# A change to a kernel

A Trainium2 kernel in Tile for eight cores. Each change is traced through the code before it is run; then its result is given, and at the end why.

## The reference

~~~python
import math
import jax, jax.numpy as jnp
from jax import lax
import numpy as np
D_MODEL = 1024
BATCH = 1
SEQ = 1024
DEPTH = 1
PLE_DIM = 256
N_DIFF_HEADS = 8
DIFF_HEAD_DIM = 64
DIFF_V_DIM = 2 * DIFF_HEAD_DIM
N_RET_HEADS = 4
RET_KEY_DIM = 128
RET_VAL_DIM = 2 * RET_KEY_DIM
D_FF = 4 * D_MODEL
Q_BLOCK = 128
RET_CHUNK = 128
EPS = 1e-6
DIFF_QK_W = N_DIFF_HEADS * 2 * DIFF_HEAD_DIM
DIFF_V_W = N_DIFF_HEADS * DIFF_V_DIM
RET_QK_W = N_RET_HEADS * RET_KEY_DIM
RET_V_W = N_RET_HEADS * RET_VAL_DIM
IN_SPLITS = (DIFF_QK_W, DIFF_QK_W, DIFF_V_W,
             RET_QK_W, RET_QK_W, RET_V_W, RET_V_W,
             D_MODEL, D_MODEL)
D_IN = sum(IN_SPLITS)
kernel_name = "hybrid_diffattn_retention_gated_block"
def rms_norm(x, g):
    xf = x.astype(jnp.float32)
    y = xf * lax.rsqrt(jnp.mean(xf * xf, axis=-1, keepdims=True) + EPS)
    return (y * g.astype(jnp.float32)).astype(x.dtype)
def alibi_slopes(n_heads):
    return 2.0 ** (-8.0 * jnp.arange(1, n_heads + 1, dtype=jnp.float32) / n_heads)
def diff_attention(q, k, v, lam):
    B, S, H, _, d = q.shape
    e = v.shape[-1]
    n_blocks = S // Q_BLOCK
    scale = d ** -0.5
    kpos = jnp.arange(S)
    slopes = alibi_slopes(H)[:, None, None, None]
    def block(i):
        start = i * Q_BLOCK
        qb = lax.dynamic_slice_in_dim(q, start, Q_BLOCK, axis=1)
        s = jnp.einsum('bqhcd,bkhcd->bhcqk', qb, k).astype(jnp.float32) * scale
        qpos = start + jnp.arange(Q_BLOCK)
        dist = (qpos[:, None] - kpos[None, :]).astype(jnp.float32)
        logits = jnp.where(dist >= 0, s - slopes * dist, -jnp.inf)
        probs = jax.nn.softmax(logits, axis=-1)
        a = probs[:, :, 0] - lam * probs[:, :, 1]
        return jnp.einsum('bhqk,bkhe->bqhe', a.astype(v.dtype), v)
    out = lax.map(block, jnp.arange(n_blocks))
    return out.transpose(1, 0, 2, 3, 4).reshape(B, S, H, e)
def retention(q, k, v):
    B, S, H, dk = q.shape
    dv = v.shape[-1]
    C = RET_CHUNK
    n_chunks = S // C
    dt = q.dtype
    log_gamma = jnp.log(1.0 - 2.0 ** (-5.0 - jnp.arange(H, dtype=jnp.float32)))
    pos = jnp.arange(C, dtype=jnp.float32)
    rel = pos[:, None] - pos[None, :]
    decay_intra = jnp.where(rel >= 0, jnp.exp(log_gamma[:, None, None] * rel), 0.0).astype(dt)
    q_decay = jnp.exp(log_gamma[None, :] * (pos[:, None] + 1.0)).astype(dt)
    k_decay = jnp.exp(log_gamma[:, None] * (C - 1.0 - pos[None, :])).astype(dt)
    chunk_decay = jnp.exp(log_gamma * C).astype(dt)
    k = k * (dk ** -0.5)
    to_chunks = lambda t: t.reshape(B, n_chunks, C, H, t.shape[-1]).transpose(1, 0, 2, 3, 4)
    qc, kc, vc = to_chunks(q), to_chunks(k), to_chunks(v)
    def step(R, inp):
        qi, ki, vi = inp
        s = jnp.einsum('bnhk,bmhk->bhnm', qi, ki) * decay_intra
        intra = jnp.einsum('bhnm,bmhv->bnhv', s, vi)
        cross = jnp.einsum('bnhk,bhkv->bnhv', qi, R) * q_decay[None, :, :, None]
        R_new = R * chunk_decay[None, :, None, None] + jnp.einsum('bmhk,bmhv,hm->bhkv', ki, vi, k_decay)
        return R_new, intra + cross
    R0 = jnp.zeros((B, H, dk, dv), dt)
    _, out = lax.scan(step, R0, (qc, kc, vc))
    return out.transpose(1, 0, 2, 3, 4).reshape(B, S, H, dv)
def setup_float32(seed: int = 0) -> dict:
    key = jax.random.key(0)
    ks = jax.random.split(key, 24)
    f32 = jnp.float32
    nrm = lambda k, shape, s: (jax.random.normal(k, shape, f32) * s)
    gain = lambda k, shape: 1.0 + 0.02 * jax.random.normal(k, shape, f32)
    L = DEPTH
    return {
        "x": nrm(ks[0], (BATCH, SEQ, D_MODEL), 1.0),
        "p": nrm(ks[1], (DEPTH, BATCH, SEQ, PLE_DIM), 1.0),
        "g_mix": gain(ks[2], (L, D_MODEL)),
        "w_in": nrm(ks[3], (L, D_MODEL, D_IN), D_MODEL ** -0.5),
        "lam_q1": nrm(ks[4], (L, DIFF_HEAD_DIM), 0.1),
        "lam_k1": nrm(ks[5], (L, DIFF_HEAD_DIM), 0.1),
        "lam_q2": nrm(ks[6], (L, DIFF_HEAD_DIM), 0.1),
        "lam_k2": nrm(ks[7], (L, DIFF_HEAD_DIM), 0.1),
        "g_diff_sub": gain(ks[8], (L, DIFF_V_DIM)),
        "g_ret_sub": gain(ks[9], (L, N_RET_HEADS, RET_VAL_DIM)),
        "w_branch_diff": nrm(ks[10], (L, DIFF_V_W, D_MODEL), DIFF_V_W ** -0.5),
        "w_branch_ret": nrm(ks[11], (L, RET_V_W, D_MODEL), RET_V_W ** -0.5),
        "w_out": nrm(ks[12], (L, D_MODEL, D_MODEL), D_MODEL ** -0.5),
        "g_mlp": gain(ks[13], (L, D_MODEL)),
        "w_ff1": nrm(ks[14], (L, D_MODEL, D_FF), D_MODEL ** -0.5),
        "w_ff2": nrm(ks[15], (L, D_FF, D_MODEL), D_FF ** -0.5),
        "g_ple": gain(ks[16], (L, D_MODEL)),
        "w_ple_gate": nrm(ks[17], (L, D_MODEL, D_MODEL), D_MODEL ** -0.5),
        "w_ple": nrm(ks[18], (L, PLE_DIM, D_MODEL), PLE_DIM ** -0.5),
        "g_final": gain(ks[19], (D_MODEL,)),
    }
def reference_float32(x, p, g_mix, w_in, lam_q1, lam_k1, lam_q2, lam_k2, g_diff_sub, g_ret_sub,
              w_branch_diff, w_branch_ret, w_out, g_mlp, w_ff1, w_ff2, g_ple, w_ple_gate,
              w_ple, g_final):
    B, S, _ = x.shape
    split_idx = list(np.cumsum(IN_SPLITS)[:-1])
    for i in range(DEPTH):
        h = rms_norm(x, g_mix[i])
        proj = h @ w_in[i]
        qa, ka, va, qr, kr, vr, gr, gate_a, gate_r = jnp.split(proj, split_idx, axis=-1)
        lam_init = 0.8 - 0.6 * math.exp(-0.3 * i)
        lam = (jnp.exp(jnp.sum(lam_q1[i] * lam_k1[i]).astype(jnp.float32))
               - jnp.exp(jnp.sum(lam_q2[i] * lam_k2[i]).astype(jnp.float32)) + lam_init)
        qa = qa.reshape(B, S, N_DIFF_HEADS, 2, DIFF_HEAD_DIM)
        ka = ka.reshape(B, S, N_DIFF_HEADS, 2, DIFF_HEAD_DIM)
        va = va.reshape(B, S, N_DIFF_HEADS, DIFF_V_DIM)
        ya = diff_attention(qa, ka, va, lam)
        ya = (rms_norm(ya, g_diff_sub[i]) * (1.0 - lam_init)).reshape(B, S, DIFF_V_W)
        qr = qr.reshape(B, S, N_RET_HEADS, RET_KEY_DIM)
        kr = kr.reshape(B, S, N_RET_HEADS, RET_KEY_DIM)
        vr = vr.reshape(B, S, N_RET_HEADS, RET_VAL_DIM)
        yr = rms_norm(retention(qr, kr, vr), g_ret_sub[i]).reshape(B, S, RET_V_W)
        yr = jax.nn.silu(gr) * yr
        mixed = (jax.nn.sigmoid(gate_a) * (ya @ w_branch_diff[i])
                 + jax.nn.sigmoid(gate_r) * (yr @ w_branch_ret[i]))
        x = x + mixed @ w_out[i]
        h2 = rms_norm(x, g_mlp[i])
        x = x + jnp.square(jax.nn.relu(h2 @ w_ff1[i])) @ w_ff2[i]
        gate_p = jax.nn.sigmoid(rms_norm(x, g_ple[i]) @ w_ple_gate[i])
        x = x + gate_p * (p[i] @ w_ple[i])
    return rms_norm(x, g_final)
_drawn_inputs = setup_float32
def setup_float32(seed=0):
    import zlib
    import numpy as np
    out = dict(_drawn_inputs(seed))
    spreads = {}
    factors = {'g_mix': 2.93,
     'lam_k1': 4.391,
     'lam_q2': 4.605,
     'g_diff_sub': 178.721,
     'g_ret_sub': 75.953,
     'g_mlp': 10.022,
     'g_ple': 200.0,
     'g_final': 22.994,
     'p': 8.0,
     'w_ple_gate': 8.0,
     'w_ple': 8.0}
    for name, (base, spread) in spreads.items():
        noise = np.random.default_rng([zlib.crc32(name.encode()), seed]).standard_normal(out[name].shape)
        drawn = base * np.exp(spread * noise) if base else spread * noise
        out[name] = __import__('jax').numpy.asarray(drawn.astype(out[name].dtype))
    for name, factor in factors.items():
        out[name] = (out[name] * factor).astype(out[name].dtype)
    return out
def setup_inputs():
    return {k: jnp.asarray(v).astype(jnp.bfloat16) for k, v in setup_float32(0).items()}
def reference(**inputs):
    out = reference_float32(**{k: v.astype(jnp.float32) for k, v in inputs.items()})
    return jax.tree.map(lambda v: v.astype(jnp.bfloat16), out)
~~~

## The kernel

This version passes the check below.

~~~python
import numpy as np
from contextlib import ExitStack
import concourse.bass as bass
import concourse.tile as tile
from concourse import mybir
from concourse.libnrt import PhysicalAddress, get_dma_mask_from_physical, logical_to_physical_core_id
F32 = mybir.dt.float32
F16 = mybir.dt.float16
BF16 = mybir.dt.bfloat16
ACT = mybir.ActivationFunctionType
ALU = mybir.AluOpType
GROUPS = [list(range(8))]
EPS = 1e-6
P = 128
NT = 8
def input_shard_spec():
    return {}
def _tables():
    f = np.float64
    ident = np.eye(P, dtype=np.float16)
    q = np.arange(P)[:, None].astype(f)
    u = np.arange(1024)[None, :].astype(f)
    bias = np.zeros((8, P, 1024), np.float16)
    for h in range(8):
        slope = 2.0 ** (-(h + 1))
        dist = q + 896 - u
        bias[h] = np.where(dist >= 0, -slope * dist, -60000.0).astype(np.float16)
    m = np.arange(P).astype(f)
    dm = np.zeros((8, P, P), np.float16)
    cst = np.zeros((8, P, 2), np.float32)
    qd = np.zeros((8, P, P), np.float32)
    for c in range(8):
        g = np.log(1.0 - 2.0 ** (-5.0 - (c // 2)))
        dm[c] = np.where(m[None, :] >= m[:, None], np.exp(-g * (m[:, None] + 1)), 0.0)
        cst[c, :, 0] = np.exp(g * (P - 1 - m))
        cst[c, :, 1] = np.exp(g * P)
        qd[c] = 128 ** -0.5 if c % 2 else np.exp(g * (m + 1))[None, :]
    return ident, bias, dm, cst, qd
def kernel(tc, ins, outs):
    nc = tc.nc
    out = outs[0]
    ident_np, bias_np, dm_np, cst_np, qd_np = _tables()
    ident_d = nc.inline_tensor(ident_np, name="ident_tab")
    bias_d = nc.inline_tensor(bias_np, name="bias_tab")
    dm_d = nc.inline_tensor(dm_np, name="dm_tab")
    cst_d = nc.inline_tensor(cst_np, name="cst_tab")
    qd_d = nc.inline_tensor(qd_np, name="qd_tab")
    pid = nc.sync.partition_id()
    w_in = ins["w_in"]
    with ExitStack() as st:
        const = st.enter_context(tc.sbuf_pool(name="const", bufs=1))
        ring = st.enter_context(tc.sbuf_pool(name="ring", bufs=13))
        small = st.enter_context(tc.sbuf_pool(name="small", bufs=4))
        attn_stack = ExitStack()
        attn = attn_stack.enter_context(tc.sbuf_pool(name="attn", bufs=1))
        ps_stack = ExitStack()
        sps = ps_stack.enter_context(tc.psum_pool(name="sps", bufs=2))
        mm = ps_stack.enter_context(tc.psum_pool(name="mm", bufs=2))
        at = ps_stack.enter_context(tc.psum_pool(name="at", bufs=1))
        def slot(shape, dt=BF16):
            return ring.tile(shape, dt, name="w", tag="w")
        issued = []
        def weights(out, in_):
            if len(issued) > 2:
                nc.sync.value_load(issued[-3][0:1, 0, 0:2].bitcast(mybir.dt.int32))
            nc.sync.dma_start(out=out, in_=in_)
            issued.append(out)
        def load_cols(src):
            r = []
            for j in range(src.shape[1] // 512):
                t = slot([P, NT, 512])
                for k in (0, 4):
                    weights(out=t[:, k:k + 4, :], in_=src[k * P:(k + 4) * P, j * 512:(j + 1) * 512]
                                      .rearrange("(k p) c -> p k c", p=P))
                r.append(t)
            return r
        def w_sec(dst, off):
            nc.sync.dma_start(
                out=dst, in_=w_in[0, :, bass.ds(off, P)].rearrange("(k p) c -> p k c", p=P)
            )
        head = pid // 2
        ident = const.tile([P, P], F16, name="ident")
        xs = [slot([P, 4, 1024]) for _ in range(2)]
        def load_x(t):
            nc.sync.dma_start(out=xs[t // 4][:, t % 4, :], in_=ins["x"][0, t * P:(t + 1) * P, :])
        load_x(0)
        load_x(1)
        nc.sync.dma_start(out=ident[:], in_=ident_d[:, :])
        load_x(2)
        load_x(3)
        grow = const.tile([32, P], BF16, name="grow")
        for j, n in enumerate(("g_mix", "g_mlp", "g_ple", "g_final")):
            src = ins[n][:] if n == "g_final" else ins[n][0, :]
            nc.sync.dma_start(out=grow[j * 8:(j + 1) * 8, :], in_=src.rearrange("(k p) -> k p", p=P))
        wq = slot([P, NT, 384])
        w_sec(wq[:, :, 0:128], pid * 128)
        w_sec(wq[:, :, 128:256], pid * 128 + 1024)
        for t in range(4, 8):
            load_x(t)
        w_sec(wq[:, :, 256:384], pid * 128 + 2048)
        biasT = attn.tile([P, 1024], F16, name="biasT")
        nc.sync.dma_start(out=biasT[:], in_=bias_d[bass.ds(pid, 1), :, :].rearrange("o p f -> p (o f)"))
        lamt = const.tile([P, 4, 64], BF16, name="lamt")
        for j, n in enumerate(("lam_q1", "lam_k1", "lam_q2", "lam_k2")):
            nc.sync.dma_start(out=lamt[:, j, :], in_=ins[n][0, :].partition_broadcast(P))
        wr = slot([P, NT, 128])
        w_sec(wr[:], head * 128 + (pid - head * 2) * 512 + 3072)
        qd = attn.tile([P, P], F32, name="qd")
        nc.sync.dma_start(out=qd[:], in_=qd_d[bass.ds(pid, 1), :, :].rearrange("o p f -> p (o f)"))
        wv = slot([P, NT, 256])
        w_sec(wv[:, :, 0:128], pid * 128 + 4096)
        w_sec(wv[:, :, 128:256], pid * 128 + 5120)
        dmT = attn.tile([P, P], F16, name="dmT")
        nc.sync.dma_start(out=dmT[:], in_=dm_d[bass.ds(pid, 1), :, :].rearrange("o p f -> p (o f)"))
        cst = const.tile([P, 2], F32, name="cst")
        nc.sync.dma_start(out=cst[:], in_=cst_d[bass.ds(pid, 1), :, :].rearrange("o p f -> p (o f)"))
        kdec, cdec = cst[:, 0:1], cst[:, 1:2]
        gcol = const.tile([P, 2], BF16, name="gcol")
        nc.sync.dma_start(
            out=gcol[:, 1:2],
            in_=ins["g_ret_sub"].rearrange("l h v -> (l h v)")[bass.ds(pid * 128, 128)].rearrange("(p o) -> p o", o=1),
        )
        nc.sync.dma_start(out=gcol[:, 0:1], in_=ins["g_diff_sub"][0, :].rearrange("(p o) -> p o", o=1))
        hT = ring.tile([P, 2, NT, 512], F16, name="hT", tag="hT", bufs=1)
        misc = slot([P, 4, 1024])
        xown, pown = misc[:, 2, :], misc[:, 3, 0:256]
        nc.sync.dma_start(out=xown, in_=ins["x"][0, bass.ds(pid * 128, 128), :])
        nc.sync.dma_start(out=pown, in_=ins["p"][0, 0, bass.ds(pid * 128, 128), :])
        wga = load_cols(w_in[0, :, 6144:7168])
        wgr = load_cols(w_in[0, :, 7168:8192])
        wpl = misc[:, 0:2, :]
        nc.sync.dma_start(out=wpl, in_=ins["w_ple"][0, :, :].rearrange("(k p) c -> p k c", p=P))
        wbd = load_cols(ins["w_branch_diff"][0, :, :])
        wbr = load_cols(ins["w_branch_ret"][0, :, :])
        wo = load_cols(ins["w_out"][0, :, :])
        wf1 = load_cols(ins["w_ff1"][0, :, :])
        wf2 = {}
        for b, fh in ((0, 0), (1, 0), (0, 1), (1, 1), (2, 0), (2, 1), (3, 0), (3, 1)):
            t = wf2[b, fh] = slot([P, 16, 256])
            for k in (0, 8):
                r0 = fh * 2048 + k * P
                weights(out=t[:, k:k + 8, :], in_=ins["w_ff2"][0, r0:r0 + 1024, b * 256:(b + 1) * 256]
                                  .rearrange("(k p) c -> p k c", p=P))
        wpg = load_cols(ins["w_ple_gate"][0, :, :])
        nc.scalar.preload_act_table_set("natural_log_exp_and_others")
        G_MLP, G_PLE, G_RET, X3 = 1.0 / 16, 1.0 / 256, 1.0 / 4096, 1.0 / 16
        eps = const.tile([P, 4], F32, name="eps")
        for j, v in enumerate((EPS, EPS * G_MLP ** 2, EPS * G_PLE ** 2, EPS * G_RET ** 2)):
            nc.vector.memset(eps[:, j:j + 1], v)
        mhalf = const.tile([P, 1], F32, name="mhalf")
        nc.vector.memset(mhalf[:], -0.5)
        ones = const.tile([P, P], BF16, name="ones")
        nc.vector.memset(ones[:], 1.0)
        identb = const.tile([P, P], BF16, name="identb")
        nc.vector.tensor_copy(identb[:], ident[:])
        warm = attn.tile([P, 512], BF16, name="warm", tag="gr", bufs=1)
        nc.vector.memset(warm[:], 0.0)
        wps = mm.tile([P, 512], F32, name="wps", tag="mm")
        for _ in range(16):
            nc.tensor.matmul(wps[:], warm[:, 0:128], warm[:], start=True, stop=True)
        gc32 = const.tile([P, 2], F32, name="gc32")
        lprod = const.tile([P, 2, 64], F32, name="lprod")
        lsum = const.tile([P, 2], F32, name="lsum")
        lexp = const.tile([P, 2], F32, name="lexp")
        neglam = const.tile([P, 1], F32, name="neglam")
        gT = const.tile([P, 4, NT], F32, name="gT")
        def rsqrt(r):
            nc.gpsimd.tensor_tensor(r, r, mhalf[:], ALU.pow)
        def rstd_wide(r, ss, n, j=0):
            nc.scalar.activation(r, ss, ACT.Ln, scale=(1.0, G_MLP ** 2, (G_PLE / X3) ** 2, G_RET ** 2)[j] / n, bias=eps[:, j:j + 1])
            return nc.scalar.activation(r, r, ACT.Exp, scale=-0.5)
        qz = attn.tile([P, 2, 1024], F16, name="qz")
        nc.gpsimd.memset(qz[64:128, 0, :], 0.0)
        nc.gpsimd.memset(qz[0:64, 1, :], 0.0)
        kT = attn.tile([P, 1024], F16, name="kT")
        vv = attn.tile([P, NT, P], F16, name="vv")
        qkr = attn.tile([P, 2, 1024], F16, name="qkr")
        qrT, krT = qkr[:, 0, :], qkr[:, 1, :]
        vr = attn.tile([P, NT, P], F16, name="vr")
        def mean_sq(xt, on_dve):
            sq = attn.tile([P, 1024], BF16, name="sq", tag="pe", bufs=4)
            ss = small.tile([P, 1], F32, name="ss")
            if on_dve:
                nc.vector.tensor_tensor_reduce(out=sq[:], in0=xt, in1=xt, scale=1.0 / 1024, scalar=0.0,
                                               op0=ALU.mult, op1=ALU.add, accum_out=ss[:])
            else:
                nc.scalar.activation(sq[:], xt, ACT.Square, scale=1.0 / 32, accum_out=ss[:])
            r = small.tile([P, 1], F32, name="r")
            nc.gpsimd.tensor_scalar(r[:], ss[:], EPS, None, ALU.add)
            rsqrt(r[:])
            return r
        def h_pairs():
            h2 = [attn.tile([P, 2, 1024], F16, name="h", tag="lg", bufs=3) for _ in range(2)]
            return [h2[t // 2][:, t % 2, :] for t in range(4)]
        def scaled(h, c, t, r):
            nc.vector.tensor_scalar(h, xs[c][:, t, :], r[:], None, ALU.mult)
        def gains():
            pg = at.tile([P, 32], BF16, name="pg", tag="pa")
            nc.tensor.transpose(pg[:], grow[:], identb[0:32, 0:32])
            nc.vector.tensor_copy(gT[:], pg[:].rearrange("p (j k) -> p j k", k=NT))
        def turned(c, hs):
            for k2 in range(4):
                pool, tag = ((mm, "mm"), (at, ("pa", "po")[k2 // 2]))[k2 % 2]
                pt = pool.tile([P, 2, 512], F16, name="pt", tag=tag)
                for k in range(2):
                    for t in range(4):
                        nc.tensor.transpose(pt[:, k, t * P:(t + 1) * P],
                                            hs[t][:, (k2 * 2 + k) * P:(k2 * 2 + k + 1) * P], ident[:])
                for k in range(2):
                    kk = k2 * 2 + k
                    if k2 % 2 == 0 or kk == 7:
                        nc.vector.tensor_scalar(hT[:, c, kk, :], pt[:, k, :], gT[:, 0, kk:kk + 1], None, ALU.mult)
                    else:
                        nc.scalar.activation(hT[:, c, kk, :], pt[:, k, :], ACT.Copy, scale=gT[:, 0, kk:kk + 1])
        def projT(w, j, c):
            ps = mm.tile([P, 512], F32, name="ps", tag="mm")
            for k in range(NT):
                nc.tensor.matmul(ps[:], w[:, k, j * P:(j + 1) * P], hT[:, c, k, :],
                                 start=(k == 0), stop=(k == NT - 1))
            return ps
        def proj_q(c):
            cs = slice(c * 512, (c + 1) * 512)
            ps = projT(wq, 0, c)
            nc.scalar.activation(qz[0:64, 0, cs], ps[0:64, :], ACT.Copy, scale=0.125)
            nc.vector.tensor_scalar(qz[64:128, 1, cs], ps[64:128, :], 0.125, None, ALU.mult)
        def proj_k(c):
            ps = projT(wq, 1, c)
            nc.scalar.copy(kT[:, c * 512:(c + 1) * 512], ps[:])
        def proj_v(c):
            ps = mm.tile([P, 4, P], F32, name="ps", tag="mm")
            for t in range(4):
                for k in range(NT):
                    nc.tensor.matmul(ps[:, t, :], hT[:, c, k, t * P:(t + 1) * P], wq[:, k, 256:384],
                                     start=(k == 0), stop=(k == NT - 1))
            nc.vector.tensor_copy(vv[:, c * 4:c * 4 + 4, :], ps[:])
        yaT = attn.tile([P, NT, P], F16, name="yaT")
        def att_scores(i):
            n = (i + 1) * P
            l2 = small.tile([P, 2], F32, name="l2")
            pexp = []
            for c in range(2):
                lg = attn.tile([P, 1024], F32, name="lg", tag="lg", bufs=3)
                last = 3.0e38
                for n0 in range(0, n, 512):
                    n1 = min(n, n0 + 512)
                    sc = sps.tile([P, 512], F32, name="sc", tag="sc")
                    nc.tensor.matmul(sc[:, :n1 - n0], qz[:, c, i * P:(i + 1) * P], kT[:, n0:n1], start=True, stop=True)
                    mx = small.tile([P, 1], F32, name="mx", bufs=6)
                    nc.vector.tensor_tensor_reduce(
                        out=lg[:, n0:n1], in0=sc[:, :n1 - n0], in1=biasT[:, 1024 - n + n0:1024 - n + n1], scale=-1.0,
                        scalar=last, op0=ALU.add, op1=ALU.min, accum_out=mx[:])
                    last = mx[:]
                pe = attn.tile([P, 1024], F16, name="pe", tag="pe", bufs=4)
                nc.scalar.activation(pe[:, :n], lg[:, :n], ACT.Exp, scale=-1.0, bias=mx[:], accum_out=l2[:, c:c + 1])
                pexp.append(pe)
            return pexp, l2
        def att_out(i, pexp, l2):
            n = (i + 1) * P
            rec = small.tile([P, 2], F32, name="rec")
            nc.vector.reciprocal(rec[:], l2[:])
            p0, p1 = pexp
            dg = attn.tile([P, 2, P], F16, name="dg", tag="dg", bufs=2)
            nc.vector.tensor_scalar(dg[:, 0, :], ident[:], rec[:, 0:1], None, ALU.mult)
            nc.vector.tensor_scalar(dg[:, 1, :], ident[:], rec[:, 1:2], neglam[:], ALU.mult, ALU.mult)
            aT = attn.tile([P, NT, P], F16, name="aT", tag="aT", bufs=2)
            for k0 in range(0, i + 1, 4):
                k1 = min(k0 + 4, i + 1)
                pool, tag = ((at, "pa"), (mm, "rt"))[k0 // 4]
                pa = pool.tile([P, 4, P], F32, name="pa", tag=tag)
                for k in range(k0, k1):
                    for c, pe in enumerate((p0, p1)):
                        nc.tensor.matmul(pa[:, k - k0, :], pe[:, k * P:(k + 1) * P], dg[:, c, :], start=(c == 0), stop=(c == 1))
                nc.scalar.copy(aT[:, k0:k1, :], pa[:, 0:k1 - k0, :])
            po = at.tile([P, 2, P], F32, name="po", tag="po")
            for k in range(i + 1):
                nc.tensor.matmul(po[:, 0, :], vv[:, k, :], aT[:, k, :], start=(k == 0), stop=(k == i))
            sq2 = attn.tile([P, P], BF16, name="sq2", tag="sq2", bufs=2)
            nc.scalar.activation(sq2[:], po[:, 0, :], ACT.Square)
            nc.tensor.matmul(po[:, 1, :], ones[:], sq2[:], start=True, stop=True)
            rb = attn.tile([P, P], F32, name="rb", tag="rb", bufs=2)
            rstd_wide(rb[:], po[:, 1, :], 128)
            nc.vector.scalar_tensor_tensor(yaT[:, i, :], po[:, 0, :], gc32[:, 0:1], rb[:], ALU.mult, ALU.mult)
        pend = []
        def attention(i):
            if i < NT:
                pend.append((i, *att_scores(i)))
            if i == NT or len(pend) > 1:
                att_out(*pend.pop(0))
        msg = attn.tile([P, NT, 192], F32, name="msg")
        yrT, ssr = msg[:, :, 0:64].bitcast(F16), msg[:, :, 64:192]
        R = attn.tile([P, NT, P], F32, name="R")
        def sigmoid(ps):
            e = attn.tile([P, 512], F32, name="e", tag="e", bufs=2)
            nc.scalar.activation(e[:], ps, ACT.Exp, scale=-1.0)
            nc.vector.tensor_scalar(e[:], e[:], 1.0e30, 1.0, ALU.min, ALU.add)
            nc.scalar.activation(e[:], e[:], ACT.Ln)
            return e
        def proj_ret(c):
            cs = slice(c * 512, (c + 1) * 512)
            ps = mm.tile([P, 4, P], F32, name="ps", tag="mm")
            for t in range(4):
                for k in range(NT):
                    nc.tensor.matmul(ps[:, t, :], hT[:, c, k, t * P:(t + 1) * P], wv[:, k, 0:128],
                                     start=(k == 0), stop=(k == NT - 1))
            nc.scalar.copy(vr[:, c * 4:c * 4 + 4, :], ps[:])
            ps = projT(wv, 1, c)
            gr = attn.tile([P, 512], F16, name="gr", tag="gr", bufs=1)
            nc.vector.tensor_scalar(gr[:], ps[:], gc32[:, 1:2], None, ALU.mult)
            e = sigmoid(ps[:])
            nc.scalar.activation(e[:], e[:], ACT.Exp, scale=-1.0)
            nc.vector.tensor_tensor(sil[:, cs], gr[:], e[:], ALU.mult)
        def proj_qk():
            mine = attn.tile([P, 1024], F16, name="mine", tag="mine", bufs=1)
            peer = attn.tile([P, 1024], F16, name="peer", tag="peer", bufs=1)
            for c in range(2):
                ps = projT(wr, 0, c)
                nc.vector.tensor_tensor(mine[:, c * 512:(c + 1) * 512].rearrange("p (j r) -> p j r", j=4),
                                        ps[:].rearrange("p (j r) -> p j r", j=4),
                                        qd[:].unsqueeze(1).broadcast_to([P, 4, P]), ALU.mult)
            with tc.collective(replica_groups=GROUPS, shared_outs=[peer[:]], sems=1, stream="pair") as cc:
                for arm in tc.SwitchCoreId([mybir.EngineType.Pool], n=256):
                    rank = arm.logical % 8
                    me, to = (logical_to_physical_core_id(arm.logical - rank + q, arm.node_id_4, trn_type="TRN2")
                              for q in (rank, rank ^ 1))
                    addr = PhysicalAddress.from_phys(to, node_id=arm.node_id_4)
                    cc.remote_dma(peer[:], mine[:], remote_sem=cc.sems[0], pid=addr.pnc, routing_id=addr.rid,
                                  dma_engine_mask=get_dma_mask_from_physical(me, to))
                    cc.wait_inc(cc.sems[0], bin(get_dma_mask_from_physical(to, me)).count("1"), acquire=[peer[:]])
            me = nc.gpsimd.partition_id()
            nc.gpsimd.tensor_copy(qkr[:, bass.ds(me % 2, 1), :], mine[:].unsqueeze(1))
            nc.gpsimd.tensor_copy(qkr[:, bass.ds(1 - me % 2, 1), :], peer[:].unsqueeze(1))
        def retention(c):
            ps = mm.tile([P, 4, P], F32, name="ps", tag="rt")
            pk = mm.tile([P, 4, P], F16, name="pk", tag="rt")
            for j in range(4):
                cs = slice((c * 4 + j) * P, (c * 4 + j + 1) * P)
                nc.tensor.matmul(ps[:, j, :], krT[:, cs], qrT[:, cs], start=True, stop=True)
            for j in range(4):
                cs = slice((c * 4 + j) * P, (c * 4 + j + 1) * P)
                nc.tensor.transpose(pk[:, j, :], krT[:, cs], ident[:])
            s16 = attn.tile([P, 4, P], F16, name="s16", tag="s16", bufs=2)
            nc.vector.tensor_tensor(s16[:], ps[:], dmT[:].unsqueeze(1).broadcast_to([P, 4, P]), ALU.mult)
            kd = attn.tile([P, 4, P], F16, name="kd", tag="kd", bufs=2)
            nc.scalar.activation(kd[:], pk[:], ACT.Copy, scale=kdec)
            pr = mm.tile([P, 4, P], F32, name="pr", tag="rt")
            for j in range(4):
                nc.tensor.matmul(pr[:, j, :], kd[:, j, :], vr[:, c * 4 + j, :], start=True, stop=True)
            for j in range(4):
                i = c * 4 + j
                if i == NT - 1:
                    break
                if i == 0:
                    nc.vector.tensor_copy(R[:, 1, :], pr[:, 0, :])
                else:
                    nc.vector.scalar_tensor_tensor(R[:, i + 1, :], R[:, i, :], cdec, pr[:, j, :], ALU.mult, ALU.add)
            rs = slice(c * 4 + 1, min(c * 4 + 5, NT))
            nc.vector.tensor_copy(R16[:, rs, :], R[:, rs, :])
            po = mm.tile([P, 4, P], F32, name="po", tag="rt")
            for j in range(4):
                i = c * 4 + j
                cs = slice(i * P, (i + 1) * P)
                nc.tensor.matmul(po[:, j, :], vr[:, i, :], s16[:, j, :], start=True, stop=(i == 0))
                if i > 0:
                    nc.tensor.matmul(po[:, j, :], R16[:, i, :], qrT[:, cs], start=False, stop=True)
            c4 = slice(c * 4, c * 4 + 4)
            sq4 = attn.tile([P, 4, P], BF16, name="sq4", tag="sq4", bufs=1)
            nc.scalar.activation(sq4[:], po[:], ACT.Square)
            nc.vector.tensor_tensor(yrT[:, c4, :], po[:], sil[:, c * 512:(c + 1) * 512].rearrange("p (j r) -> p j r", j=4), ALU.mult)
            p2 = mm.tile([P, 4, P], F32, name="p2", tag="rt")
            nc.tensor.matmul(p2[:], ones[:], sq4[:], start=True, stop=True)
            nc.scalar.copy(ssr[:, c4, :], p2[:])
        def a2a(*pairs):
            with tc.collective(replica_groups=GROUPS, shared_outs=[d[:] for d, _ in pairs], sems=len(pairs)) as cc:
                for sem, (dst, src) in zip(cc.sems, pairs):
                    inc = cc.remote_dma_broadcast_einops(dst[:], src[:], remote_sem=sem, rearrange="R p S f -> S p R f")
                    cc.wait_inc(sem, inc, acquire=[dst[:]])
        xT = const.tile([P, NT, P], BF16, name="xT")
        hown = attn.tile([P, NT, P], F16, name="hown")
        pT = attn.tile([P, 2, P], F16, name="pT")
        xg = const.tile([P, NT, P], F16, name="xg")
        def own_rows():
            pt = mm.tile([P, NT, P], BF16, name="ptx", tag="rt")
            for k in range(NT):
                nc.tensor.transpose(pt[:, k, :], xown[:, k * P:(k + 1) * P], identb[:])
            nc.vector.tensor_copy(xT[:], pt[:])
            me = nc.gpsimd.partition_id()
            nc.gpsimd.tensor_copy(hown[:].unsqueeze(1), hT[:, bass.ds(me // 4, 1), :, bass.ds((me % 4) * P, P)])
            p16 = attn.tile([P, 256], F16, name="p16")
            nc.vector.tensor_copy(p16[:], pown)
            ppt = mm.tile([P, 2, P], F16, name="ppt", tag="rt")
            for k in range(2):
                nc.tensor.transpose(ppt[:, k, :], p16[:, k * P:(k + 1) * P], ident[:])
            nc.vector.tensor_copy(pT[:], ppt[:])
            nc.gpsimd.tensor_tensor(xg[:], xT[:], gT[:, 1, :].unsqueeze(2).broadcast_to([P, NT, P]), ALU.mult)
        hp = const.tile([P, 1024], F16, name="hp")
        def ple_rows():
            for hf in range(2):
                ps = mm.tile([P, 512], F32, name="ps", tag="mm")
                for k in range(2):
                    nc.tensor.matmul(ps[:], pT[:, k, :], wpl[:, k, hf * 512:(hf + 1) * 512], start=(k == 0), stop=(k == 1))
                nc.scalar.activation(hp[:, hf * 512:(hf + 1) * 512], ps[:], ACT.Copy, scale=0.5 * X3)
        with tc.manual_schedule(engines={mybir.EngineType.DVE, mybir.EngineType.Activation, mybir.EngineType.Pool}):
            h0, h1 = h_pairs(), h_pairs()
            rs = [mean_sq(xs[0][:, t, :], t == 1) for t in range(4)]
            scaled(h0[0], 0, 0, rs[0])
            scaled(h0[1], 0, 1, rs[1])
            gains()
            scaled(h0[2], 0, 2, rs[2])
            scaled(h0[3], 0, 3, rs[3])
            turned(0, h0)
            rs = [mean_sq(xs[1][:, 0, :], False), mean_sq(xs[1][:, 1, :], True)]
            proj_q(0)
            rs.append(mean_sq(xs[1][:, 2, :], False))
            scaled(h1[0], 1, 0, rs[0])
            scaled(h1[1], 1, 1, rs[1])
            proj_k(0)
            rs.append(mean_sq(xs[1][:, 3, :], False))
            scaled(h1[2], 1, 2, rs[2])
            proj_v(0)
            scaled(h1[3], 1, 3, rs[3])
            turned(1, h1)
        nc.vector.tensor_scalar(gT[:, 1, :], gT[:, 1, :], G_MLP, None, ALU.mult)
        nc.vector.tensor_scalar(gT[:, 2, :], gT[:, 2, :], G_PLE / X3, None, ALU.mult)
        nc.vector.tensor_scalar(gc32[:, 0:1], gcol[:, 0:1], 0.8, None, ALU.mult)
        nc.vector.tensor_scalar(gc32[:, 1:2], gcol[:, 1:2], G_RET, None, ALU.mult)
        for j in range(2):
            nc.vector.tensor_tensor(lprod[:, j, :], lamt[:, 2 * j, :], lamt[:, 2 * j + 1, :], ALU.mult)
        nc.vector.reduce_sum(lsum[:], lprod[:], axis=mybir.AxisListType.X)
        nc.scalar.activation(lexp[:], lsum[:], ACT.Exp)
        nc.vector.scalar_tensor_tensor(neglam[:], lexp[:, 1:2], -0.2, lexp[:, 0:1], ALU.add, ALU.subtract)
        attention(0)
        attention(1)
        proj_q(1)
        proj_k(1)
        proj_v(1)
        attention(2)
        attention(3)
        proj_qk()
        R16 = attn.tile([P, NT, P], F16, name="R16", tag="mine", bufs=1)
        sil = attn.tile([P, 1024], F16, name="sil", tag="peer", bufs=1)
        own_rows()
        attention(4)
        attention(5)
        proj_ret(0)
        attention(6)
        retention(0)
        attention(7)
        proj_ret(1)
        attention(8)
        ple_rows()
        retention(1)
        rmsg = ring.tile([P, NT, 192], F32, name="rmsg", tag="hT", bufs=1)
        yaA = const.tile([P, NT, P], F16, name="yaA")
        yrR, ssA = rmsg[:, :, 0:64].bitcast(F16), rmsg[:, :, 64:192]
        a2a((yaA, yaT), (rmsg, msg))
        sg = const.tile([P, 2, NT, P], F16, name="sg")
        for a, w in ((0, wga), (1, wgr)):
            for hf in range(2):
                ps = mm.tile([P, 4, P], F32, name="ps", tag="mm")
                for j in range(4):
                    for k in range(NT):
                        nc.tensor.matmul(ps[:, j, :], w[hf][:, k, j * P:(j + 1) * P], hown[:, k, :],
                                         start=(k == 0), stop=(k == NT - 1))
                e = sigmoid(ps[:].rearrange("p j r -> p (j r)"))
                nc.scalar.activation(sg[:, a, hf * 4:hf * 4 + 4, :], e[:].rearrange("p (j r) -> p j r", j=4), ACT.Exp, scale=-1.0)
        ps_stack.close()
        attn_stack.close()
        late = st.enter_context(tc.sbuf_pool(name="late", bufs=1, reuse_waits="tile"))
        rp = st.enter_context(tc.psum_pool(name="rp", bufs=8, reuse_waits="tile"))
        def bank():
            return rp.tile([P, 512], F32, name="b", tag="b")
        def stage(w, rhs, evict, ks=6):
            pss = [bank() for _ in range(4)]
            for lo, hi in ((0, ks), (ks, NT)):
                for n in range(4):
                    for k in range(lo, hi):
                        nc.tensor.matmul(pss[n][:, 0:P], w[0][:, k, n * P:(n + 1) * P], rhs[:, k, :],
                                         start=(k == 0), stop=(k == NT - 1))
                    if hi == NT:
                        evict(n, pss[n][:, 0:P])
            for n in range(4, 8):
                ps = bank()
                for k in range(NT):
                    nc.tensor.matmul(ps[:, 0:P], w[1][:, k, (n - 4) * P:(n - 3) * P], rhs[:, k, :],
                                     start=(k == 0), stop=(k == NT - 1))
                evict(n, ps[:, 0:P])
        gB = late.tile([P, 1024], BF16, name="gB")
        nc.sync.dma_start(out=gB[:], in_=ins["g_final"][:].partition_broadcast(P))
        order = ExitStack()
        order.enter_context(tc.manual_schedule(engines={mybir.EngineType.PE, mybir.EngineType.Activation, mybir.EngineType.DVE}))
        mr = late.tile([P, NT, P], F32, name="mr")
        m16 = late.tile([P, NT, P], F16, name="m16")
        later = []
        def flush(keep=0):
            while len(later) > keep:
                later.pop(0)()
        ssH = late.tile([P, 4, P], F32, name="ssH")
        def ev_diff(n, ps):
            nc.vector.tensor_tensor(mr[:, n, :], ps, sg[:, 0, n, :], ALU.mult)
            if n == 3:
                for h in (0, 2):
                    nc.vector.tensor_tensor(ssH[:, h:h + 2, :], ssA[:, 2 * h:2 * h + 4:2, :], ssA[:, 2 * h + 1:2 * h + 4:2, :], ALU.add)
                    rstd_wide(ssH[:, h:h + 2, :], ssH[:, h:h + 2, :], 256, 3)
            if n in (4, 6):
                h = n - 4
                yh = yrR[:, 2 * h:2 * h + 4, :].rearrange("p (h o) r -> p h o r", o=2)
                nc.vector.tensor_tensor(yh, yh, ssH[:, h:h + 2, :].unsqueeze(2).broadcast_to([P, 2, 2, P]), ALU.mult)
        def ev_ret(n, ps):
            t = late.tile([P, P], F32, name="t", tag="t", bufs=3)
            nc.vector.tensor_tensor(t[:], ps, sg[:, 1, n, :], ALU.mult)
            flush()
            later.append(lambda: nc.vector.tensor_tensor(m16[:, n, :], t[:], mr[:, n, :], ALU.add))
        stage(wbd, yaA, ev_diff)
        stage(wbr, yrR, ev_ret, 4)
        flush()
        x1T = late.tile([P, NT, P], F32, name="x1T")
        x1g = late.tile([P, NT, P], F16, name="x1g")
        ss1 = bank()
        def ev_out(n, ps):
            nc.vector.scalar_tensor_tensor(x1g[:, n, :], ps, gT[:, 1, n:n + 1], xg[:, n, :], ALU.mult, ALU.add)
            nc.vector.tensor_tensor(x1T[:, n, :], ps, xT[:, n, :], ALU.add)
            sq = late.tile([P, P], BF16, name="sqb", tag="sqb", bufs=8)
            nc.scalar.activation(sq[:], x1T[:, n, :], ACT.Square)
            if n >= 4:
                flush(2)
            later.append(lambda: nc.tensor.matmul(ss1[:, 0:P], ones[:], sq[:], start=(n == 0), stop=(n == NT - 1)))
        stage(wo, m16, ev_out)
        fT = late.tile([P, 32, P], F16, name="fT")
        r1 = late.tile([P, P], F32, name="r1")
        def ev_ff1(f0, ps, nf):
            u = late.tile([P, nf, P], F32, name="u", tag=f"u{nf}", bufs=2)
            nc.vector.tensor_tensor(u[:], ps, r1[:].unsqueeze(1).broadcast_to([P, nf, P]), ALU.mult)
            nc.vector.scalar_tensor_tensor(fT[:, f0:f0 + nf, :], u[:], 0.0, u[:], ALU.max, ALU.mult)
        pss = [bank() for _ in range(4)]
        for lo, hi in ((0, 6), (6, NT)):
            for j in range(4):
                for k in range(lo, hi):
                    nc.tensor.matmul(pss[j][:, 0:P], wf1[0][:, k, j * P:(j + 1) * P], x1g[:, k, :],
                                     start=(k == 0), stop=(k == NT - 1))
            flush()
        rstd_wide(r1[:], ss1[:, 0:P], 1024, 1)
        nc.scalar.activation(small.tile([P, 1], F32, name="tl")[:], r1[:, 0:1], ACT.Tanh)
        nc.gpsimd.tensor_scalar(x1T[:], x1T[:], X3, None, ALU.mult)
        for j in range(4):
            ev_ff1(j, pss[j][:, 0:P].unsqueeze(1), 1)
        for b in range(1, 8):
            ps = bank()
            for j in range(4):
                for k in range(NT):
                    nc.tensor.matmul(ps[:, j * P:(j + 1) * P], wf1[b][:, k, j * P:(j + 1) * P], x1g[:, k, :],
                                     start=(k == 0), stop=(k == NT - 1))
            ev_ff1(b * 4, ps[:].rearrange("p (j r) -> p j r", j=4), 4)
        x2T = late.tile([P, NT, P], F16, name="x2T")
        x2g = late.tile([P, NT, P], F16, name="x2g")
        ss2 = bank()
        x2r = rp.tile([P, NT, P], F16, name="x2r", tag="b")
        def ev_ff2(n, ps):
            nc.vector.scalar_tensor_tensor(x2T[:, n, :], ps, X3, x1T[:, n, :], ALU.mult, ALU.add)
            nc.vector.tensor_scalar(x2g[:, n, :], x2T[:, n, :], gT[:, 2, n:n + 1], None, ALU.mult)
            sq = late.tile([P, P], BF16, name="sqb", tag="sqb", bufs=8)
            nc.scalar.activation(sq[:], x2T[:, n, :], ACT.Square)
            def sums():
                nc.tensor.matmul(ss2[:, 0:1], sq[:], ones[:, 0:1], start=(n == 0), stop=(n == NT - 1))
                nc.tensor.transpose(x2r[:, n, :], x2T[:, n, :], ident[:])
            if n >= 4:
                flush(1)
            later.append(sums)
        def ff2_half(ps, n, fh):
            w = wf2[n // 2, fh]
            for f in range(16):
                nc.tensor.matmul(ps[:, 0:P], w[:, f, (n % 2) * P:(n % 2 + 1) * P], fT[:, fh * 16 + f, :],
                                 start=(fh == 0 and f == 0), stop=(fh == 1 and f == 15))
        pss = [bank() for _ in range(4)]
        for fh in range(2):
            for n in range(4):
                ff2_half(pss[n], n, fh)
                if fh:
                    ev_ff2(n, pss[n][:, 0:P])
        for n in range(4, 8):
            ps = bank()
            ff2_half(ps, n, 0)
            ff2_half(ps, n, 1)
            ev_ff2(n, ps[:, 0:P])
        xh = late.tile([P, 1024], F16, name="xh")
        x3 = late.tile([P, 1024], F16, name="x3")
        x3g = late.tile([P, 1024], F16, name="x3g")
        r2 = late.tile([P, 1], F32, name="r2")
        ssc = late.tile([P, 4], F32, name="ssc")
        pre = late.tile([P, 1], F32, name="pre")
        def gate(ps, g, ks):
            for k in ks:
                nc.tensor.matmul(ps[:, 0:256], x2g[:, k, :], wpg[g // 2][:, k, (g % 2) * 256:(g % 2 + 1) * 256],
                                 start=(k == 0), stop=(k == NT - 1))
        pps = [bank() for _ in range(5)]
        gate(pps[0], 0, range(7))
        flush()
        nc.vector.tensor_scalar(r2[:], ss2[:, 0:1], 4 * (G_PLE / X3) ** 2 / 1024, 4 * EPS * G_PLE ** 2, ALU.mult, ALU.add)
        rsqrt(r2[:])
        gate(pps[0], 0, range(7, 8))
        x2f = x2r[:].rearrange("p j r -> p (j r)")
        for hf in range(2):
            c5 = slice(hf * 512, (hf + 1) * 512)
            nc.vector.tensor_tensor(xh[:, c5], x2f[:, c5], hp[:, c5], ALU.add)
        for g in (1, 2):
            gate(pps[g], g, range(NT))
        for h in range(2):
            for k in range(NT):
                nc.tensor.matmul(pps[3 + h][:, 0:P], x2g[:, k, :], wpg[1][:, k, 256 + h * P:384 + h * P],
                                 start=(k == 0), stop=(k == NT - 1))
        CUT = (0, 256, 512, 768, 896, 1024)
        cols = [slice(a, b) for a, b in zip(CUT, CUT[1:])]
        ths = {}
        def tanh(g):
            ths[g] = late.tile([P, 256], F16, name="th", tag="th", bufs=3)[:, 0:CUT[g + 1] - CUT[g]]
            nc.scalar.activation(ths[g], pps[g][:, 0:CUT[g + 1] - CUT[g]], ACT.Tanh, scale=r2[:])
        def square(g):
            nc.scalar.activation(late.tile([P, 256], BF16, name="sqc", tag="sqc", bufs=2)[:], x3[:, cols[g]],
                                 ACT.Square, scale=1.0 / 32, accum_out=ssc[:, g:g + 1])
        def gated(g):
            nc.vector.tensor_tensor(ths[g], ths[g], hp[:, cols[g]], ALU.mult)
        def summed(g):
            nc.vector.tensor_tensor(x3[:, cols[g]], ths[g], xh[:, cols[g]], ALU.add)
        def gained(g, eng):
            eng.tensor_tensor(x3g[:, cols[g]], x3[:, cols[g]], gB[:, cols[g]], ALU.mult)
        tanh(0)
        tanh(1)
        gated(0)
        summed(0)
        square(0)
        gained(0, nc.gpsimd)
        gated(1)
        tanh(2)
        summed(1)
        square(1)
        gained(1, nc.gpsimd)
        tanh(3)
        gated(2)
        nc.vector.scalar_tensor_tensor(pre[:], ssc[:, 0:1], EPS * X3 * X3, ssc[:, 1:2], ALU.add, ALU.add)
        summed(2)
        tanh(4)
        square(2)
        gained(2, nc.gpsimd)
        gated(3)
        summed(3)
        gated(4)
        summed(4)
        nc.vector.tensor_tensor(pre[:], pre[:], ssc[:, 2:3], ALU.add)
        cols[3:] = [slice(768, 1024)]
        r3 = ssc[:, 3:4]
        nc.vector.tensor_tensor_reduce(out=late.tile([P, 256], BF16, name="sqd")[:], in0=x3[:, cols[3]], in1=x3[:, cols[3]],
                                       scale=1.0 / 1024, scalar=pre[:], op0=ALU.mult, op1=ALU.add, accum_out=r3)
        rsqrt(r3)
        gained(3, nc.vector)
        W = 1024 // 4
        yo = late.tile([P, 1024], BF16, name="yo")
        for c0 in range(0, 1024, W):
            if c0 < 640:
                nc.vector.tensor_scalar(yo[:, c0:c0 + W], x3g[:, c0:c0 + W], r3, None, ALU.mult)
            else:
                nc.scalar.activation(yo[:, c0:c0 + W], x3g[:, c0:c0 + W], ACT.Copy, scale=r3)
        order.close()
        near = slot([P, 4, 3, W])
        far = ring.tile([P, 4, 4, W], BF16, name="far", tag="hT", bufs=1)
        NEAR = [(near[:, c], slice(0, P), c * W, W) for c in range(4)]
        FAR = [(far[:, c], slice(0, P), c * W, W) for c in range(4)]
        with tc.collective(replica_groups=GROUPS, shared_outs=[near[:], far[:]], sems=8) as cc:
            for arm in tc.SwitchCoreId([mybir.EngineType.Pool], n=256):
                rank = arm.logical % 8
                phys = [logical_to_physical_core_id(arm.logical - rank + q, arm.node_id_4, trn_type="TRN2") for q in range(8)]
                to = PhysicalAddress.from_phys(phys[0], node_id=arm.node_id_4)
                masks = [get_dma_mask_from_physical(q, phys[0]) for q in phys]
                if rank == 0:
                    cc.wait_entry_barrier(synchronizes=[near[:], far[:]])
                    for pieces, sems, ranks in ((NEAR, cc.sems[:4], (1, 2, 3)), (FAR, cc.sems[4:], (4, 5, 6, 7))):
                        for (dst, rows, _, _), sem in zip(pieces, sems):
                            cc.wait_inc(sem, sum(bin(masks[q]).count("1") for q in ranks), acquire=[dst[rows]])
                else:
                    pieces, sems, first = (NEAR, cc.sems[:4], 1) if rank < 4 else (FAR, cc.sems[4:], 4)
                    for (dst, rows, c0, n), sem in zip(pieces, sems):
                        cc.remote_dma(dst[rows, rank - first, :], yo[rows, c0:c0 + n], remote_sem=sem, pid=to.pnc,
                                      routing_id=to.rid, dma_engine_mask=masks[rank])
        with tc.If(pid == 0):
            nc.sync.dma_start(out=out[0, 0:P, :], in_=yo[:])
            turns = [(*piece, *who) for pair in zip(NEAR, FAR) for piece, who in zip(pair, ((1, 3), (4, 4)))]
            for src, rows, c0, n, first, ranks in turns:
                dst = out[0, first * P:(first + ranks) * P, c0:c0 + n].rearrange("(r p) f -> p r f", p=P)
                nc.sync.dma_start(out=dst[rows], in_=src[rows])
~~~

## The check

Each version is built for the chip and then run in the instruction-level simulator with its race detector on. The run must end, and the outputs must be finite and agree with the reference within bounds. A version can fail by a data race, a semaphore race, a deadlock, NaN or inf, wrong values, a read of memory that it has not written, or a refusal by the build. The simulator fills memory that was never written with NaN and refuses most reads of bytes that still belong to an earlier tile. Tile gives a tile its slot at its first write; tiles of one tag take their slots in the order in which the code first writes them, while other ready work may be reordered; a deadlock over slots is found when the kernel is built.

## Change 1, to the kernel above

~~~diff
--- before.py
+++ after.py
@@ -177,16 +177,22 @@
         qkr = attn.tile([P, 2, 1024], F16, name="qkr")
         qrT, krT = qkr[:, 0, :], qkr[:, 1, :]
         vr = attn.tile([P, NT, P], F16, name="vr")
-        def mean_sq(xt, on_dve):
+        def mean_sq(xt, cut):
             sq = attn.tile([P, 1024], BF16, name="sq", tag="pe", bufs=4)
-            ss = small.tile([P, 1], F32, name="ss")
-            if on_dve:
-                nc.vector.tensor_tensor_reduce(out=sq[:], in0=xt, in1=xt, scale=1.0 / 1024, scalar=0.0,
-                                               op0=ALU.mult, op1=ALU.add, accum_out=ss[:])
+            ss = small.tile([P, 2], F32, name="ss")
+            r = small.tile([P, 1], F32, name="r")
+            if cut:
+                nc.scalar.activation(sq[:, :cut], xt[:, :cut], ACT.Square, scale=1.0 / 32, accum_out=ss[:, 0:1])
+            if cut < 1024:
+                nc.vector.tensor_tensor_reduce(out=sq[:, cut:], in0=xt[:, cut:], in1=xt[:, cut:], scale=1.0 / 1024, scalar=EPS,
+                                               op0=ALU.mult, op1=ALU.add, accum_out=ss[:, 1:2])
+            if cut == 0:
+                nc.gpsimd.tensor_tensor(r[:], ss[:, 1:2], mhalf[:], ALU.pow)
+                return r
+            if cut < 1024:
+                nc.gpsimd.tensor_tensor(r[:], ss[:, 0:1], ss[:, 1:2], ALU.add)
             else:
-                nc.scalar.activation(sq[:], xt, ACT.Square, scale=1.0 / 32, accum_out=ss[:])
-            r = small.tile([P, 1], F32, name="r")
-            nc.gpsimd.tensor_scalar(r[:], ss[:], EPS, None, ALU.add)
+                nc.gpsimd.tensor_scalar(r[:], ss[:, 0:1], EPS, None, ALU.add)
             rsqrt(r[:])
             return r
         def h_pairs():
@@ -198,20 +204,21 @@
             pg = at.tile([P, 32], BF16, name="pg", tag="pa")
             nc.tensor.transpose(pg[:], grow[:], identb[0:32, 0:32])
             nc.vector.tensor_copy(gT[:], pg[:].rearrange("p (j k) -> p j k", k=NT))
-        def turned(c, hs):
-            for k2 in range(4):
-                pool, tag = ((mm, "mm"), (at, ("pa", "po")[k2 // 2]))[k2 % 2]
-                pt = pool.tile([P, 2, 512], F16, name="pt", tag=tag)
-                for k in range(2):
-                    for t in range(4):
-                        nc.tensor.transpose(pt[:, k, t * P:(t + 1) * P],
-                                            hs[t][:, (k2 * 2 + k) * P:(k2 * 2 + k + 1) * P], ident[:])
-                for k in range(2):
-                    kk = k2 * 2 + k
-                    if k2 % 2 == 0 or kk == 7:
-                        nc.vector.tensor_scalar(hT[:, c, kk, :], pt[:, k, :], gT[:, 0, kk:kk + 1], None, ALU.mult)
+        def turned(c, hs, step=2):
+            pts = [((mm, "mm"), (at, ("pa", "po")[k2 // 2]))[k2 % 2] for k2 in range(4)]
+            pts = [pool.tile([P, 2, 512], F16, name="pt", tag=tag) for pool, tag in pts]
+            for t0 in range(0, 4, step):
+                ts = slice(t0 * P, (t0 + step) * P)
+                for t in range(t0, t0 + step):
+                    for kk in range(NT):
+                        nc.tensor.transpose(pts[kk // 2][:, kk % 2, t * P:(t + 1) * P], hs[t][:, kk * P:(kk + 1) * P], ident[:])
+                yield
+                for kk in range(NT):
+                    src, dst = pts[kk // 2][:, kk % 2, ts], hT[:, c, kk, ts]
+                    if kk in (0, 1, 3, 5, 7):
+                        nc.vector.tensor_scalar(dst, src, gT[:, 0, kk:kk + 1], None, ALU.mult)
                     else:
-                        nc.scalar.activation(hT[:, c, kk, :], pt[:, k, :], ACT.Copy, scale=gT[:, 0, kk:kk + 1])
+                        nc.scalar.activation(dst, src, ACT.Copy, scale=gT[:, 0, kk:kk + 1])
         def projT(w, j, c):
             ps = mm.tile([P, 512], F32, name="ps", tag="mm")
             for k in range(NT):
@@ -401,24 +408,29 @@
                 nc.scalar.activation(hp[:, hf * 512:(hf + 1) * 512], ps[:], ACT.Copy, scale=0.5 * X3)
         with tc.manual_schedule(engines={mybir.EngineType.DVE, mybir.EngineType.Activation, mybir.EngineType.Pool}):
             h0, h1 = h_pairs(), h_pairs()
-            rs = [mean_sq(xs[0][:, t, :], t == 1) for t in range(4)]
+            rs = [mean_sq(xs[0][:, t, :], cut) for t, cut in enumerate((1024, 0, 1024))]
             scaled(h0[0], 0, 0, rs[0])
+            gains()
+            rs.append(mean_sq(xs[0][:, 3, :], 512))
             scaled(h0[1], 0, 1, rs[1])
-            gains()
+            turn = turned(0, h0)
+            next(turn)
             scaled(h0[2], 0, 2, rs[2])
+            next(turn)
             scaled(h0[3], 0, 3, rs[3])
-            turned(0, h0)
-            rs = [mean_sq(xs[1][:, 0, :], False), mean_sq(xs[1][:, 1, :], True)]
+            next(turn, None)
+            rs = [mean_sq(xs[1][:, 0, :], 1024), mean_sq(xs[1][:, 1, :], 0)]
             proj_q(0)
-            rs.append(mean_sq(xs[1][:, 2, :], False))
+            rs.append(mean_sq(xs[1][:, 2, :], 1024))
             scaled(h1[0], 1, 0, rs[0])
             scaled(h1[1], 1, 1, rs[1])
             proj_k(0)
-            rs.append(mean_sq(xs[1][:, 3, :], False))
+            rs.append(mean_sq(xs[1][:, 3, :], 1024))
             scaled(h1[2], 1, 2, rs[2])
             proj_v(0)
             scaled(h1[3], 1, 3, rs[3])
-            turned(1, h1)
+            for _ in turned(1, h1, 4):
+                pass
         nc.vector.tensor_scalar(gT[:, 1, :], gT[:, 1, :], G_MLP, None, ALU.mult)
         nc.vector.tensor_scalar(gT[:, 2, :], gT[:, 2, :], G_PLE / X3, None, ALU.mult)
         nc.vector.tensor_scalar(gc32[:, 0:1], gcol[:, 0:1], 0.8, None, ALU.mult)
~~~

### Trace

1. The hunks in order.
 - `mean_sq(xt, cut)`: `ss` grows to [P, 2]. The sum of squares may be split between ScalarE (columns below `cut`) and VectorE (the rest). Touches `sq` (tag "pe", 4 slots), `ss`, `r`, `mhalf`.
 - `turned(c, hs, step=2)`: becomes a generator that makes four `pt` tiles at once (mm "mm" twice, at "pa", at "po"). It transposes `step` row tiles per round, yields, then evicts to `hT`.
 - The call sequence: `gains()` moves earlier, row 3 of the first half uses `cut=512`, `turn = turned(0, h0)` is driven by three `next` calls interleaved with `scaled`, and `turned(1, h1, 4)` is drained by a `for`.

2. `mean_sq`, arithmetic.
 - `cut=1024`: ScalarE writes `ss[:, 0:1]` as the sum of (x/32)^2, the mean square; GpSimd adds `EPS`, then `rsqrt`. `ss[:, 1:2]` is not written, and this arm does not read it.
 - `cut=0`: VectorE starts its sum from `scalar=EPS` with scale 1/1024 and writes `ss[:, 1:2]`. Then `nc.gpsimd.tensor_tensor(r[:], ss[:, 1:2], mhalf[:], ALU.pow)` gives (mean + EPS)^-0.5 and returns. `ss[:, 0:1]` is not read.
 - `cut=512`: both halves are written, `EPS` sits in the VectorE half once, and `ALU.add` joins them before `rsqrt`.
 Every column read has a writer ahead of it. GpSimd operands are all SBUF, which is legal since its one barred memory is PSUM. `mhalf` is memset earlier. This hunk closes.

3. Slots of the small tiles and `sq`. `ss` and `r` have four slots each. For c=0 the live scales are rs[0] to rs[3], four of them, and `scaled(h0[0], 0, 0, rs[0])` precedes the fourth `mean_sq`. The first `mean_sq` of c=1 needs a fifth `r`, hence rs[0]'s slot, whose reader `scaled(h0[0])` stands earlier in the VectorE order. No cycle arises. `sq` writes disjoint halves `[:, :512]` and `[:, 512:]`, and nothing reads them.

4. PSUM slots for four tiles at once. `pts` takes ("mm", "pa", "mm", "po"). Each `pt` is 2 × 512 × 2 = 2048 bytes, one bank. "mm" has two slots, one held by `wps` until its last warm-up matmul; no eviction is needed for that one, so `pts[2]` gets it after those matmuls. "pa" is held by `pg` until `nc.vector.tensor_copy(gT[:], ...)`. That copy now stands in the VectorE order ahead of `scaled(h0[1])`, and so ahead of anything depending on the transposes. Is there a cycle through `pts[1]`? Its first transpose needs `gT` copied; the copy needs `grow`, `identb` and the earlier `scaled(h0[0])` only. It closes.

5. Generator order for c=0. The body of one round is: transposes for `t in range(t0, t0 + step)`, then `yield`, then evictions. With `step=2`:
 - First `next(turn)`: t0=0, transposes of hs[0] and hs[1], stop at the yield. Both rows were written by `scaled(h0[0], ...)` and `scaled(h0[1], ...)` before it.
 - `scaled(h0[2], 0, 2, rs[2])` writes hs[2].
 - Second `next(turn)`: resumes after the yield, evicts columns 0:256 for eight kk, then the loop goes to t0=2 and issues transposes for `range(2, 4)`, that is t=2 and t=3, before the next yield.
 - `scaled(h0[3], 0, 3, rs[3])` comes after that.
 - Third `next(turn, None)`: evicts columns 256:512 and ends.
 Does the transpose of t=3 have a writer ahead of it?

6. The t=3 trips. `nc.tensor.transpose(pts[kk // 2][:, kk % 2, t * P:(t + 1) * P], hs[t][:, kk * P:(kk + 1) * P], ident[:])` with t=3, kk=0 reads `hs[3][:, 0:128]`; kk=7 reads `hs[3][:, 896:1024]`. By `h2[t // 2][:, t % 2, :]`, hs[3] is half 1 of the second "h" tile, bytes 2048 to 4095 per partition. The only earlier write to that tile is `scaled(h0[2])`, which fills half 0, bytes 0 to 2047. So eight transposes read 2 KiB per partition with no earlier writer in the code.

7. Could scheduling put `scaled(h0[3])` first? Dependences are drawn from the access history in the order the code runs. When the transpose is traced there is no write of hs[3] for it to wait on; when `scaled(h0[3])` is traced it is a write after a read and must wait for the eight transposes. PE is outside the `manual_schedule` engine set here, yet that edge holds for any reordering. The write therefore always comes after the read, which is ordered, so this is no race.

8. What the bytes hold. The tile takes a slot of tag "lg" at its first write, `scaled(h0[2])`. It is the second tile written under that tag, with three slots, so it does not reuse the first tile's slot. `attn` is open since the start with no pool closed before it, so no earlier tile held those bytes. They have never been written, and the simulator's fill there is NaN. Had execution gone on, the NaN would pass through the identity matmul into columns 384:512 of all four `pts`, and then into `hT[:, 0, kk, 384:512]`.

9. The second half. `turned(1, h1, 4)` has t0=0 only. The `for` issues all four rows' transposes after `scaled(h1[3])`, then evicts 512 columns. Its reads have writers. h1's two tiles need a third and a fourth "lg" slot, the fourth being h0's first tile, released after the t=0 and t=1 transposes. The "mm" slots come back after `proj_q(0)`, `proj_k(0)` and `proj_v(0)` are evicted. This closes.

10. Bank sharing. Round one's evictions read columns 0:256 of a bank while round two's transposes write 256:512 of it. The Trainium skill's PSUM page says any two engines on one bank and quadrant collide whatever the columns. Tile serializes two engines on one bank within a tensor, and the evictions are traced before those transposes. ScalarE (kk=2, 4, 6) and VectorE (kk=3, 5, 7) sharing a bank are held apart the same way. The 2-byte transposes write even, aligned runs of 128 and nothing accumulates in these banks, so cleared `has_written` bits do no harm.

11. Weighing. The arithmetic, slots and banks close. The fault in steps 5 to 8 is certain on every schedule: the second `next(turn)` issues transposes of h0[3] one line before `scaled(h0[3], 0, 3, rs[3])` writes it. The first event is a read of never-written SBUF, with NaN as its consequence, so the nearest alternative label is NaN on the way. The forecast is a failure by reading unwritten memory.

Verdict before the run: it reads memory that it has not written, or goes out of bounds (chance of passing: 2 in 100).

### Result

The version produced NaN or inf.

~~~text
concourse.bass_interp.WorkerFailure: Worker process crashed during simulation: 1 (exit code 1), 2 (exit code 1), 3 (exit code 1), 4 (exit code 1), 5 (exit code 1), 6 (exit code 1), 7 (exit code 1), 8 (exit code 1)
Worker 1 raised bass_rust.NonfiniteError: pt_442 has 16384 nan elements, 50%
(The other workers' errors are in this exception's `raised`, and on stderr.)
~~~

## Trying a fix

Steps 5 to 8 found it. The likely site is an eviction in the third `next`: its source spans 128 x 256 = 32768 elements of `pt_442`, and the t=3 transpose filled 128 x 128 = 16384 of them, 50%, with NaN.

~~~diff
--- before.py
+++ after.py
@@ -417,6 +417,6 @@
             next(turn)
             scaled(h0[2], 0, 2, rs[2])
+            scaled(h0[3], 0, 3, rs[3])
             next(turn)
-            scaled(h0[3], 0, 3, rs[3])
             next(turn, None)
             rs = [mean_sq(xs[1][:, 0, :], 1024), mean_sq(xs[1][:, 1, :], 0)]
~~~

Both rows of the second round now have their writers before the second `next`, while the first round's transposes still precede `scaled(h0[2])`. No tile or slot is added. `scaled(h0[3])` needs only rs[3] and its own half of the second "h" tile, so moving it ahead of the evictions makes no cycle. The failed run stopped early, so a later fault in the second half or in rounding could still show; the trace closes those parts. Chance of passing: 93 in 100.

The patched version passed the check.

The pass confirms that writing row 3 before round two's transposes is enough, and that the rest of the change runs; the patched version was not run on a chip. The patch cures the fault, but VectorE's round-one evictions, and with them the t=2 transposes, now stand behind `scaled(h0[3])`: that overlap is given up. The forecast's "needs only rs[3]" is false: `scaled` also reads `xs[0][:, 3, :]`, loaded earlier.

## Why change 1 failed

A `next` runs from one `yield` to the following one, so with a single `yield` per round it carries the old round's evictions and the new round's transposes together. By Python's order, each row of the new round must be written before that `next`. Before the change, `turned(0, h0)` was called after all four `scaled` calls.

On a chip the run would be harmed too (not run): by the code, `hT[:, 0, kk, 384:512]` would get whatever SBUF held, never the normalised row tile, and the projections read it.

The trace in hindsight. The forecast was right in its cause, though it named the unwritten read itself as the failure. Steps 5 and 6 decided it: "the loop goes to t0=2 and issues transposes for `range(2, 4)`", with no writer of `hs[3]` yet. The simulator's report came on `pt` as a NonfiniteError, the label that step 11 had ranked second. The patched version keeps the lines that steps 2, 3, 4, 9 and 10 cover; its pass agrees with them in the simulator, and no second fault showed.

To carry over. When a function is turned into a generator so that producers can be interleaved with it, list what runs between each pair of yields, since a `next` resumes past the old round's tail into the next round's reads. Check that every part of a tile that those reads touch is written before that `next`: here the tile had been written, but only in its other half.
